# A change to a kernel

A Trainium2 kernel in raw Bass. Each change is traced through the code before it is run; then its result is given, and at the end why.

## The inputs

From the reference program:

~~~python
D_MODEL = 2048
BATCH = 1
SEQ = 256
DEPTH = 1
HEAD_DIM = 128
N_ATTN_HEADS = 8
ATTN_WIDTH = N_ATTN_HEADS * HEAD_DIM
N_CONV_GROUPS = 8
CONV_CH = N_CONV_GROUPS * HEAD_DIM
MIX_WIDTH = ATTN_WIDTH + CONV_CH
IN_COLS = 3 * ATTN_WIDTH + 2 * CONV_CH
CONV_K = 31
MOBA_BLOCK = 256
MOBA_TOPK = 3
Q_CHUNK = 128
D_FF = -(-8 * D_MODEL // (3 * 256)) * 256
N_MOD = 6
RMS_EPS = 1e-6
LN_EPS = 1e-5
NEG_INF = -1e30
CTX_LEN = 256
GRID_W = 64
N_MIXERS = 3
MIXER_NA = 0
MIXER_GMLP = 1
MIXER_CONV = 2
NA_HEADS = 16
HEAD_DIM_2 = D_MODEL // NA_HEADS
WIN_H = 8
WIN_W = 16
QROWS = 2
GM_WIDTH = 2 * D_MODEL
GM_GROUPS = 16
GM_GROUP_DIM = GM_WIDTH // GM_GROUPS
GM_CHUNK = 128
FFN_DIM = 5504
EPS = 1e-6
_drawn_inputs = setup_inputs
def setup_inputs(seed=0):
    out = dict(first_inputs(seed))
    for name, value in second_inputs(seed + 1).items():
        if name != "x":
            out[name + "_2"] = value
    return out
def setup_inputs(seed=0):
    import zlib
    import numpy as np
    out = dict(_drawn_inputs(seed))
    spreads = {}
    factors = {'mix_pre_g': 8.0,
     'mix_post_g': 8.0,
     'conv_b': 5.942,
     'conv_ln_g': 8.0,
     'conv_ln_b': 8.0,
     'ffn_pre_g': 7.252,
     'ffn_post_g': 8.0,
     'norm_mix_g_2': 8.0,
     'b_ada_2': 3.362,
     'na_q_g_2': 8.0,
     'na_k_g_2': 8.0,
     'na_rpb_2': 8.0,
     'ffn_conv_b_2': 42.974,
     'norm_ffn_g_2': 8.0}
    for name, (base, spread) in spreads.items():
        noise = np.random.default_rng([zlib.crc32(name.encode()), seed]).standard_normal(out[name].shape)
        drawn = base * np.exp(spread * noise) if base else spread * noise
        out[name] = __import__('jax').numpy.asarray(drawn.astype(out[name].dtype))
    for name, factor in factors.items():
        out[name] = (out[name] * factor).astype(out[name].dtype)
    return out
~~~

## The kernel

This version passes the check below. Parts that the changes do not touch are left out, as marked.

~~~python
from contextlib import ExitStack
import concourse.bass as bass
from concourse import mybir
F32 = mybir.dt.float32
F32R = mybir.dt.float32r
ALU = mybir.AluOpType
ACT = mybir.ActivationFunctionType
AX = mybir.AxisListType.X
P = 128
D = 2048
KD = D // P
SEQ = 256
NT = SEQ // P
HD = 128
C = 512
GH = C // HD
TILE = 1024
RING = 4
CT = KD * C // TILE
H1 = 8
TAPS = 31
# ... lines 22 to 27 left out
ROWS = SEQ // GRID
RPB_H, RPB_W = 15, 31
DR = 2 * ROWS - 1
# ... lines 31 to 35 left out
T_AG = 0
T_QKV1 = T_AG + 4 * CT
T_OUT1 = T_QKV1 + 6 * CT
T_FF1 = T_OUT1 + 2 * KD
# ... lines 40 to 46 left out
def program(nc, ins, out):
    ctx = ExitStack()
    with ctx:
        names = [0]
        base = -(-nc.sbuf_base // 64) * 64
        def at(name, shape, offset, dt=F32):
            return nc.alloc_sbuf_tensor_at(name, shape, dt, offset=base + offset)
        KB = 1024
        x = at("x", [P, NT, D], 0)
        tmp = at("tmp", [P, D], 16 * KB)
# ... lines 57 to 61 left out
        h_hi, h_lo = h_both[:, 0, :, :], h_both[:, 1, :, :]
# ... lines 63 to 72 left out
        PADT = TAPS - 1 + SEQ
        u_pad = at("u_pad", [P, H1, PADT], 144 * KB)
        causal = at("causal", [P, NT, SEQ], 154 * KB)
# ... lines 76 to 85 stand in the diff
        k_t = at("k_t", [P, GH, 2 * SEQ], E + 4 * KB)
        v_n = at("v_n", [P, 2 * NT, C], E + 12 * KB)
        p_t = at("p_t", [P, 2, C], E + 20 * KB)
        bias_t = at("bias_t", [P, 2, SEQ], E + 24 * KB)
        diag = at("diag", [P, 4, P], E + 24 * KB)
        ctx_n = [at("ctx_n0", [P, D], E + 8 * KB), at("ctx_n1", [P, D], E - 4 * KB)]
# ... lines 92 to 114 left out
        xn_t = at("xn_t", [P, KD, SEQ], E)
        h_f0 = at("h_f0", [P, 4, SEQ], 16 * KB)
        slots = [at(f"slot{n}", [P, 4, C], a) for n, a in
# ... lines 118 to 122 left out
        sums = at("sums", [P, C], E + 24 * KB)
# ... lines 124 to 129 left out
        ident = at("ident", [P, P], S0)
        ones = at("ones", [P, P], S0 + 512)
        vecs = at("vecs", [P, 112], S0 + 1024)
        cact = at("cact", [P, 48], S0 + 1472)
        fcw = at("fcw", [P, 4, 86], S0 + 1664)
        qg = at("qg", [P, HD], S0 + 3040)
        kg = at("kg", [P, HD], S0 + 3552)
        cols = at("cols", [P, 10, KD], S0 + 4064)
        stat = at("stat", [P, 64], S0 + 4704)
        eps_rms = at("eps_rms", [P, 1], S0 + 4960)
        eps_ln = at("eps_ln", [P, 1], S0 + 4992)
        pick = at("pick", [P, 32], S0 + 5024)
# ... lines 142 to 148 left out
        ps = ctx.enter_context(nc.psum_tensor("ps", [P, 8, C], F32))
        rows_d = nc.dram_tensor("rpb_rows", (GRID, H2 * DR, GRID), F32, kind="Internal").ap()
        skew_d = nc.dram_tensor("rpb_skewed", (GRID, H2 * DR, GRID), F32, kind="Internal").ap()
# ... lines 152 to 156 left out
        def sem(name):
            return ctx.enter_context(nc.semaphore(name))
        raw_landed = [sem(f"raw_landed{i}") for i in range(RING)]
        hi_ready = sem("hi_ready")
        lo_ready = sem("lo_ready")
        tile_used = sem("tile_used")
# ... lines 163 to 168 stand in the diff
        sel_ready = sem("sel_ready")
# ... lines 170 to 173 left out
        xt_used = sem("xt_used")
        hf_ready = sem("hf_ready")
# ... lines 176 to 178 left out
        vec_landed = sem("vec_landed")
        small_landed = sem("small_landed")
        x_landed = sem("x_landed")
# ... lines 182 to 188 left out
        tr_done = [sem(f"tr_done{i}") for i in range(2)]
        tr_free = [sem(f"tr_free{i}") for i in range(2)]
        pair_free = [sem(f"pair_free{i}") for i in range(3)]
        cact_ready = sem("cact_ready")
        ss_ready = sem("ss_ready")
        xn_ready = sem("xn_ready")
        hhi_ready = sem("hhi_ready")
        hlo_ready = sem("hlo_ready")
# ... lines 197 to 234 left out
        x_ready = sem("x_ready")
# ... lines 236 to 242 stand in the diff
                        ("end", 0)):
# ... lines 244 to 278 left out
        DVE_CONV_OPS = len(DVE_CONV) * TAPS
        def conv_operands(c, tap):
            return (ff[:, H1 + c, :], u_pad[:, c, tap:tap + SEQ],
                    cvec[:, 3 * H1 + c * TAPS + tap:3 * H1 + c * TAPS + tap + 1])
        def key_tiles(u, nkt):
# ... lines 284 to 304 stand in the diff
            return 3, (g - SH2_FIRST[0] if g in SH2_FIRST else g - SH2_LAST[0] + 8)
        def tile_before(g):
            return PAIRS_AFTER[(g - START_GROUPS) // 2]
        block = ctx.enter_context(nc.Block())
        @block.sync
        def _(sp):
            def tile_cols(T, j, w, j2, col, width=C):
                s = j % RING
                dst = raw[:, s, 0:2 * width].rearrange("p (k n) -> p k n", k=2)
                src = w.rearrange("(k p) n -> p k n", p=P)[:, 2 * j2:2 * j2 + 2, bass.ds(col, width)]
                sp.wait_ge(lo_ready, T + j + 1)
                sp.dma_start(dst, src).then_inc(raw_landed[s], 16)
            def tile_rows(T, j, w, row, half):
                s = j % RING
                src = w[bass.ds(row, P), half * TILE:(half + 1) * TILE]
# ... lines 320 to 324 left out
                sp.dma_start(raw[:, s, :], ins["w_in_tiles"][chunk * CT + j]).then_inc(raw_landed[s], 16)
            def unit(w, sec, n, row, half):
                src = w[bass.ds(row, P), sec * D + half * TILE:sec * D + (half + 1) * TILE]
                sp.wait_ge(ada_used, n + 1)
                sp.dma_start(ada[:, half, :], src).then_inc(ada_landed[half], 16)
            w_out1, w_gate, w_up1, w_down1 = (ins[k][0] for k in ("w_out", "w_gate", "w_up", "w_down"))
# ... lines 331 to 336 left out
            def mixer_tile(n):
                if n < START_TILES:
                    tile_in(n, ag_chunk(*((0, 0), (0, 1), (1, 0))[n % 3]), n // 3)
                elif n < T_QKV1:
                    tile_in(n, ag_chunk(1, 1), n - START_TILES)
                elif n < T_OUT1:
                    i, j = (n - T_QKV1) // (3 * CT), (n - T_QKV1) % (3 * CT)
                    tile_in(n, 2 * (j // CT) + i, j % CT)
# ... lines 345 to 361 stand in the diff
                    if j < CT:
# ... lines 363 to 479 left out
        def _(pool):
            steps = [0]
            def link(ins_):
                steps[0] += 1
                ins_.then_inc(pool_step, 1)
                pool.wait_ge(pool_step, steps[0])
# ... lines 486 to 494 left out
            pool.dma_start(ada_rows[4:28, :], ins["ada_b"].rearrange("a (r n) -> (a r) n", n=C)).then_inc(rows_landed, 16)
# ... lines 496 to 503 left out
            for c in range(4):
                link(pool.memset(pick_c[32 * c:32 * c + 1, :, c:c + 1], 1.0))
            pool.sem_inc(const_ready, 1)
            link(pool.memset(causal[:, :, :], 0.0))
# ... lines 508 to 534 stand in the diff
            lo_dr, lane = RPB_H // 2 - (ROWS - 1), GRID - 1 - RPB_W // 2
# ... lines 536 to 542 left out
            def broadcast_gate(row):
                for c in range(4):
# ... lines 545 to 552 stand in the diff
                if g in range(40, 48):
                    table_heads(2 * (g - 40))
                if g == 58:
                    pool.wait_ge(table_landed, 16 * H2)
                    link(pool.tensor_scalar(tab[:, :], tab[:, :], 1.0 / SCALE, None, ALU.mult))
            pool.wait_ge(acc_clear, 1)
            pool.dma_start(acc_s[0:1, :], ins["ada_b"][0:1, 4 * D:5 * D]).then_inc(scale_bias, 16)
            for k in range(KD):
                src = ins["ada_w"][0][k * P:(k + 1) * P, 4 * D:5 * D].rearrange("p (c n) -> p c n", c=2)
                if k < 2:
                    pool.wait_ge(group_done, GROUPS - 2 + k)
# ... lines 564 to 609 left out
            def unit_bias(i, u):
                c = u % 2
                pool.wait_ge(max_ready, i * PER_GROUP + (UNITS1 + u - 1))
                for r in range(2):
                    src = skew_d[:, bass.ds(i * (GH * DR) + (u // 2 * DR + ROWS - 1 - 2 * c - r), ROWS), :]
# ... lines 615 to 627 left out
        def _(act):
            steps = [0]
            def link(ins_):
                steps[0] += 1
                ins_.then_inc(act_step, 1)
                act.wait_ge(act_step, steps[0])
            def hi(T, j, sooner=0):
                s = j % RING
                act.wait_ge(raw_landed[s], T * (16 // RING) + 16 * (j // RING + 1))
                act.wait_ge(tile_used, T + (j + 1 - sooner))
                act.activation(w_hi[:, s, :], raw[:, s, :], ACT.Copy).then_inc(hi_ready, 1)
            def last_tile_hi(T, j):
                s = j % RING
                act.wait_ge(raw_landed[s], T * (16 // RING) + 16 * (j // RING + 1))
# ... lines 642 to 653 stand in the diff
                act.wait_ge(ss_ready, ss + 1)
                act.activation(stat[:, 36 + n % 4:37 + n % 4], stat[:, 32 + n % 4:33 + n % 4], ACT.Sqrt,
                               scale=1.0 / D, bias=eps_rms[:, :]).then_inc(std_ready, 1)
            def row_squares(ss, src, n, hold=None):
# ... lines 658 to 661 left out
            def modulated(n0, m_, s_, order, idx):
                (ts, k0, nk), b, n = order[s_], 1 - s_ % 2, n0 + s_
                w = len(ts) * P
                act.wait_ge(tr_done[b], m_ + s_ // 2 + 1)
                if n >= 2:
                    act.wait_ge(hlo_ready, n - 1)
# ... lines 668 to 670 left out
                s.then_inc(tr_free[b], 1)
            def ctx_modulated(e):
                for b in range(2):
                    act.wait_ge(tr_done[b], M["ctx"] + e + 1)
                    act.wait_ge(hlo_ready, 28 + 2 * e + b - 1)
                    for k in range(2):
                        kk = 4 * e + 2 * b + k
# ... lines 678 to 733 stand in the diff
                for t in range(NT):
# ... lines 735 to 737 left out
            def conv_products(times):
                for _ in range(times):
# ... lines 740 to 747 left out
                    for c in range(c0, c1):
                        dst, src, wv = conv_operands(c, tap)
                        if tap == 0:
                            s = act.activation(dst, src, ACT.Identity, scale=wv, bias=cvec[:, c:c + 1])
                        else:
                            s = act.activation(taps[:, a % 2, c - c0, :], src, ACT.Copy, scale=wv)
# ... lines 754 to 759 stand in the diff
                        act.dma_start(post1[32 * r:32 * r + 32, :],
                                      ins["mix_post_g"][0:1, r * C:(r + 1) * C].to_broadcast([32, C])).then_inc(post_landed, 16)
                    act.wait_ge(pair_free[0], 2)
                mixer_hi(START_TILES + n + 3)
# ... lines 764 to 766 left out
            def attention(U, Mb, nkt, head, beside, tight=False):
                def exp(u):
                    act.wait_ge(max_ready, U + (u + 1))
                    act.activation(prob_of(u, nkt), prob_of(u, nkt), ACT.Exp, scale=-1.0,
                                   bias=stat[:, u % 2:u % 2 + 1], accum_out=stat[:, 4 + u % 2:5 + u % 2]).then_inc(exp_ready, 1)
# ... lines 772 to 1070 left out
            def qkv2(i, shift=0, following=True):
# ... lines 1072 to 1074 left out
                def squares(b, n):
                    act.wait_ge(sq_read, SQ + n)
                    act.activation(p_t[:, :, :], ps[:, 2 * b:2 * b + 2, :], ACT.Square).then_inc(sq_ready, 1)
                    act.wait_ge(head_ss, i * 3 + (n + 1))
                    act.activation(stat[:, 16:24], stat[:, 8:16], ACT.Sqrt, scale=1.0 / HD,
                                   bias=eps_rms[:, :]).then_inc(head_std, 1)
# ... lines 1081 to 1175 left out
        def _(dve):
            steps = [0]
            def link(ins_, off=0):
                steps[0] += 1
                ins_.then_inc(dve_step, 1)
                dve.wait_ge(dve_step, off + steps[0])
            def lo(T, j):
                s = j % RING
                dve.wait_ge(hi_ready, T + (j + 1))
                dve.tensor_tensor(w_lo[:, s, :], raw[:, s, :], w_hi[:, s, :].bitcast(F32), ALU.subtract).then_inc(lo_ready, 1)
# ... lines 1186 to 1189 left out
            def unit(n, k, half, vec, acc, then_ctx=None):
# ... lines 1191 to 1193 left out
                ins_ = dve.scalar_tensor_tensor(out=a, in0=ada[:, half, :], scalar=cact[:, bass.ds(k + vec * KD, 1)],
                                                in1=a, op0=ALU.mult, op1=ALU.add)
                if then_ctx is not None:
                    a2 = then_ctx[:, half * TILE:(half + 1) * TILE]
                    ins_ = dve.scalar_tensor_tensor(out=a2, in0=ada[:, half, :], scalar=cact[:, bass.ds(k + 2 * KD, 1)],
# ... lines 1199 to 1228 left out
            def read_row(n, post=None):
                dve.wait_ge(row_summed, n)
                if post is not None:
                    ins_ = dve.tensor_tensor(gate_row[:, :], ps[:, 6, :], post[:, :], ALU.mult)
# ... lines 1233 to 1243 left out
            def split(n, b, m_, at_, f, hi_, lo_):
                dve.wait_ge(tr_free[b], m_)
                dve.tensor_copy(hi_[at_], f).then_inc(hhi_ready, 1)
                dve.wait_ge(hhi_ready, n + 1)
                dve.tensor_tensor(lo_[at_], f, hi_[at_].bitcast(F32), ALU.subtract).then_inc(hlo_ready, 1)
            def split_rows(n0, m_, s_, order):
                ts, k0, nk = order[s_]
                w = len(ts) * P
                split(n0 + s_, 1 - s_ % 2, m_ + s_ // 2 + 1, (slice(None), slice(k0, k0 + nk), slice(ts[0] * P, ts[0] * P + w)),
                      h_f[:, s_ % 2, 0:nk * w].rearrange("p (k n) -> p k n", k=nk), h_hi, h_lo)
            def split_ctx(e):
                for b in range(2):
                    k = 4 * e + 2 * b
                    split(28 + 2 * e + b, b, M["ctx"] + e + 1, (slice(None), slice(k, k + 2), slice(0, SEQ)),
# ... lines 1258 to 1282 stand in the diff
                dve.wait_ge(group_done, G1_ALL[-1] + 1)
                dve.tensor_tensor(ada_rows[:, :], ps[:, 6, :], post1[:, :], ALU.mult).then_inc(tr_free[0], 1)
            def second_shift():
# ... lines 1286 to 1318 stand in the diff
                if n == tile_before(SH2_LAST[-1]) + RING + 2:
                    second_shift()
                lo(T_AG, n)
            def conv_in(i, a, pair):
                dve.wait_ge(pair_free[1], i + 2)
                for t in range(NT):
                    s = dve.tensor_tensor(u_pad[:, i * GH + 2 * t:i * GH + 2 * t + 2, TAPS - 1:PADT],
# ... lines 1326 to 1332 stand in the diff
                mixer_lo(START_TILES + n + 3)
            conv_in(1, 4, 2)
            def softmax(U, Mb, nkt, bias, landed, beside, tight=False):
                def max_of(u):
# ... lines 1337 to 1339 left out
                    slots = 4 if nkt == NT else 2
                    if u >= slots:
                        dve.wait_ge(tr_done[b], Mb + ((u - slots) // 2 + 1))
# ... lines 1343 to 1357 left out
                for u in range(PER_GROUP):
# ... lines 1359 to 1364 left out
                    dve.tensor_scalar(pr, pr, stat[:, 6 + b:7 + b], None, ALU.mult).then_inc(p_ready, 1)
                    if not tight:
                        beside(u)
                    elif u + 1 < PER_GROUP:
                        max_of(u + 1)
# ... lines 1370 to 1375 stand in the diff
                    if taps_done[1] == len(CONV_ROUNDS):
# ... lines 1377 to 1387 left out
                    dve.tensor_tensor(dst, dst, taps[:, a % 2, 0:c1 - c0, :], ALU.add).then_inc(conv_add, 1)
            def conv_taps():
# ... lines 1390 to 1394 left out
                dst, src, wv = conv_operands(c, tap)
# ... lines 1396 to 1885 left out
        def _(pe):
# ... lines 1887 to 1892 left out
            def bank_free(b, m_):
                if not (isinstance(m_, int) and m_ == 0):
                    pe.wait_ge(tr_free[b], m_)
# ... lines 1896 to 2080 left out
                    tile(j, BOTH)
                    beside(j - RING)
# ... lines 2083 to 2116 stand in the diff
                slot, (sec, k) = slot_of(g), rows_of(g)
                b = int(sec == 3)
                if g == G1_ALL[0]:
                    pe.wait_ge(tr_free[b], M["a_g1"])
                    for c in range(4):
                        pe.matmul(ps[32 * c:32 * c + 1, 6 + b, :], pick_c[:, 0, c:c + 1], ada_rows[:, :], start=True, stop=False)
                if g == SH2_FIRST[0]:
                    pe.wait_ge(tr_free[b], M["a_g1"])
                    pe.matmul(ps[:, 6 + b, :], ident[:, :], ada_rows[:, :], start=True, stop=False)
                if g == SH2_LAST[0]:
                    pe.wait_ge(tr_free[b], M["a_sh2"])
                    pe.matmul(ps[:, 6 + b, :], ident[:, :], sums[:, :], start=True, stop=False)
                pe.wait_ge(slot_landed[slot], 16 * slot_uses(g))
                last = g in (SH2_FIRST[-1], G1_ALL[-1], SH2_LAST[-1])
                for r in range(4):
                    mm = pe.matmul(ps[32 * r:32 * r + 1, 6 + b, :], cact[:, k:k + 1], slots[slot][:, r, :],
                                   start=False, stop=last)
                    if last and r == 2:
                        mm.then_inc(tr_done[b], 1)
                mm.then_inc(group_done, 1)
            def pick_shift():
                pe.wait_ge(tr_free[1], M["a_sh2"] + 1)
                bank_free(0, M["a_sh2"])
                for k in range(4):
                    mm = pe.matmul(ps[:, 6, 4 * k:4 * k + 4], sums[:, k * P:(k + 1) * P], pick_c[:, 1, :],
                                   start=True, stop=True)
                mm.then_inc(tr_done[0], 1)
# ... lines 2144 to 2204 stand in the diff
                for g in range(START_GROUPS, GROUPS):
                    if tile_before(g) == n:
                        rows_group(g)
            def mixer_columns(n0, pair, use):
# ... lines 2209 to 2215 stand in the diff
            def attention(U, Mb, nkt, first, beside, tight=False, v_there=lambda: None):
# ... lines 2217 to 2221 left out
                def values(u):
                    pe.wait_ge(tr_free[u % 2], Mb + (u // 2 + 1))
# ... lines 2224 to 2287 left out
                    attention(0, M["att1a"], NT, qk_written, lambda u: columns_tile(T, 3 * CT, u, 2, USE2["q1"] + 1), v_there=v_written)
# ... lines 2289 to 2502 left out
            wide_chunk(T + 2 * CT, 0, 1, i + 1 + USE1["up2"], TAILC)
# ... lines 2504 to 2513 stand in the diff
    from concourse.bass_utils import run_bass_kernel_spmd
# ... lines 2515 to 2522 stand in the diff
        if a is None:
            a = np.ascontiguousarray(inputs[name])
        arrays[f"in_{name}"] = a
        ins[name] = nc.dram_tensor(f"in_{name}", a.shape, mybir.dt.from_np(a.dtype), kind="ExternalInput").ap()
    out = nc.dram_tensor("out", (1, SEQ, D), F32, kind="ExternalOutput").ap()
# ... lines 2528 to 2530 left out
~~~

## The check

Each version is built for the chip and then run in the instruction-level simulator with its race detector on. The run must end, and the outputs must be finite and agree with the reference within bounds. A version can fail by a data race, a semaphore race, a deadlock, NaN or inf, wrong values, a read of memory that it has not written, or a refusal by the build. The simulator fills memory that was never written with NaN and refuses most reads of bytes that still belong to an earlier tile.

## Change 1, to the kernel above

~~~diff
--- before.py
+++ after.py
@@ -76,10 +76,8 @@
         cvec = at("cvec", [P, 24 + H1 * TAPS], 156 * KB)
         mean1 = at("mean1", [P, P], 158 * KB)
         rstd_ln = at("rstd_ln", [P, SEQ], 159 * KB)
-        st_vec = at("st_vec", [112, P], 128 * KB)
-        st_c24 = at("st_c24", [24, P], 128 * KB + 512)
-        st_cw = at("st_cw", [TAPS, H1 * P], 129 * KB)
-        st_fc = at("st_fc", [86, 4, P], 133 * KB)
+        rstd_bc = at("rstd_bc", [P, SEQ], 196 * KB)
+        bias_c = at("bias_c", [P, 2, KD], 197 * KB)
         taps = at("taps", [P, 2, 4, SEQ], 168 * KB)
         E = 176 * KB
         q_t = at("q_t", [P, GH, SEQ], E)
@@ -163,6 +161,9 @@
         ada_landed = [sem(f"ada_landed{i}") for i in range(2)]
         slot_landed = [sem(f"slot_landed{i}") for i in range(5)]
         first_landed = [sem(f"first_landed{i}") for i in range(4)]
+        row_squared = sem("row_squared")
+        rstd_spread = sem("rstd_spread")
+        rstd_read = sem("rstd_read")
         group_done = sem("group_done")
         scale_landed = [sem(f"scale_landed{i}") for i in range(2)]
         scale_bias = sem("scale_bias")
@@ -236,7 +237,7 @@
         dve_step = sem("dve_step")
         act_step = sem("act_step")
         M, m = {}, 0
-        for name, n in (("vec", 2), ("start", 8), ("a_g1", 1), ("att1a", 4), ("a_sh2", 1),
+        for name, n in (("start", 8), ("a_g1", 1), ("att1a", 4), ("a_sh2", 1),
                         ("ln", 1), ("att1", 4), ("a_sc2", 1), ("x2", 5),
                         ("b_sh1", 1), ("b_sc1", 1), ("lat", 5), ("ctx", 4),
                         ("qkv2", 14), ("b_sh2", 1), ("qkv2b", 10), ("att2", 4), ("b_sc2", 1), ("x7", 5),
@@ -284,21 +285,20 @@
             return u % NT + 1 if nkt == NT else nkt
         def prob_of(u, nkt):
             return prob_1[:, u % 4, 0:key_tiles(u, nkt) * P] if nkt == NT else prob[:, u % 2, :]
-        QUARTERS = 4
+        EIGHTHS = 8
+        EC = D // EIGHTHS
         START_TILES = 3 * CT
-        START_GROUPS = 8 * QUARTERS
+        START_GROUPS = 4 * EIGHTHS
         GROUPS = START_GROUPS + 32
-        def sums_of(q):
-            return q % 2, q // 2
-        def sums_bank(q):
-            return q % 2, M["start"] + q // 2 * 2
+        def sums_bank(e):
+            return e % 2, M["start"] + e // 2 * 2
         def slot_of(g):
             return g % 4 if g < START_GROUPS else (0, 1, 4)[(g - START_GROUPS) % 3]
         def slot_uses(g):
-            return sum(slot_of(o) == slot_of(g) for o in range(4, g + 1))
+            return sum(slot_of(o) == slot_of(g) for o in range(0 if g < START_GROUPS else START_GROUPS, g + 1))
         SH2_FIRST, G1_ALL, SH2_LAST = range(START_GROUPS, START_GROUPS + 8), range(START_GROUPS + 8, START_GROUPS + 24), \
             range(START_GROUPS + 24, GROUPS)
-        PAIRS_AFTER = (20, 23, 27, 31, 33, 36, 39, 41, 43, 45, 47, 49, 64, 66, 68, 70)
+        PAIRS_AFTER = (24, 26, 28, 31, 33, 36, 39, 41, 43, 45, 47, 49, 64, 66, 68, 70)
         def rows_of(g):
             if g in G1_ALL:
                 return 2, g - G1_ALL[0]
@@ -345,17 +345,23 @@
                 else:
                     out_tile(T_OUT1, n - T_OUT1, w_out1, ORDER1)
             sp.dma_start(x[:, :, :], ins["x"][0].rearrange("(t p) d -> p t d", p=P)).then_inc(x_landed, 16)
+            def first_group(g):
+                if g >= 4:
+                    sp.wait_ge(group_done, g - 3)
+                sp.dma_start(slots[slot_of(g)][:, :, :], ins["ada_first"][g]).then_inc(first_landed[slot_of(g)], 16)
             for g in range(4):
-                sp.dma_start(slots[g][:, :, :], ins["ada_first"][g]).then_inc(first_landed[g], 16)
-            sp.wait_ge(x_landed, 16)
-            for n in range(T_FF1):
-                if RING <= n < 2 * RING:
-                    sp.wait_ge(group_done, n + 4)
-                elif 2 * RING <= n < 20:
-                    q, o = divmod(n - 2, 6)
-                    sp.wait_ge(group_done, 8 * q + (4, 5, 6, 7, 8, 10)[o])
-                elif n == 20:
-                    sp.wait_ge(group_done, START_GROUPS - 1)
+                first_group(g)
+            for n in range(3):
+                mixer_tile(n)
+            for e in range(1, EIGHTHS):
+                first_group(4 * e)
+                first_group(4 * e + 1)
+                mixer_tile(3 * e)
+                first_group(4 * e + 2)
+                first_group(4 * e + 3)
+                mixer_tile(3 * e + 1)
+                mixer_tile(3 * e + 2)
+            for n in range(START_TILES, T_FF1):
                 mixer_tile(n)
             def gate_up(T0, w_g, w_u, off):
                 def one(i, j):
@@ -508,27 +514,15 @@
             pool.affine_select(out=causal[:, :, :], in_=causal[:, :, :], compare_op=ALU.is_ge, fill=NEG, base=0,
                                pattern=[[P, NT], [-1, SEQ]], channel_multiplier=1).then_inc(const_ready, 1)
             def group(g):
-                slot = slot_of(g)
-                if g < START_GROUPS:
-                    src = ins["ada_first"][g]
+                slot, (sec, k) = slot_of(g), rows_of(g)
+                src = ins["ada_w"][0][k * P:(k + 1) * P, sec * D:(sec + 1) * D].rearrange("p (r n) -> p r n", r=4)
+                if slot == 4 and g < START_GROUPS + 3:
+                    pool.wait_ge(hlo_ready, EIGHTHS)
+                elif g < START_GROUPS + 3:
+                    pool.wait_ge(group_done, START_GROUPS - 4 + slot + 1)
                 else:
-                    sec, k = rows_of(g)
-                    src = ins["ada_w"][0][k * P:(k + 1) * P, sec * D:(sec + 1) * D].rearrange("p (r n) -> p r n", r=4)
-                if g < START_GROUPS:
-                    pool.wait_ge(group_done, g - 3)
-                elif slot == 4 and g < START_GROUPS + 3:
-                    pool.wait_ge(hlo_ready, 8)
-                elif START_GROUPS <= g < START_GROUPS + 3:
-                    pool.wait_ge(group_done, START_GROUPS - 4 + slot + 1)
-                elif g >= START_GROUPS:
                     pool.wait_ge(group_done, g - 2)
                 pool.dma_start(slots[slot][:, :, :], src).then_inc(slot_landed[slot], 16)
-            for n, name in enumerate(("conv_b", "conv_ln_g", "conv_ln_b")):
-                pool.dma_start(st_c24[H1 * n:H1 * (n + 1), :], ins[name].rearrange("a (r n) -> (a r) n", n=P))\
-                    .then_inc(small_landed, 16)
-            pool.dma_start(st_cw[:, :], ins["conv_w"][0]).then_inc(small_landed, 16)
-            pool.dma_start(st_fc[:, 0:3, :], ins["ffn_conv_w_2"][0].rearrange("t (r n) -> r t n", n=P)).then_inc(small_landed, 16)
-            pool.dma_start(st_fc[:, 3, :], ins["ffn_conv_b_2"][0].rearrange("(r n) -> r n", n=P)).then_inc(small_landed, 16)
             pool.memset(u_pad[:, :, 0:TAPS - 1], 0.0).then_inc(const_ready, 1)
             link(pool.memset(tab[:, :], 0.0))
             rpb = ins["na_rpb_2"][0]
@@ -545,8 +539,12 @@
                     gates[0] += 1
                     pool.partition_broadcast(acc0[:, c * C:(c + 1) * C], row[32 * c:32 * c + 1, :]).then_inc(gate_ready, 1)
                     pool.wait_ge(gate_ready, gates[0])
-            for g in range(4, GROUPS):
+            pool.wait_ge(hlo_ready, EIGHTHS)
+            pool.dma_start(cvec[:, :], ins["conv_columns"]).then_inc(small_landed, 16)
+            for g in range(START_GROUPS, GROUPS):
                 group(g)
+                if g == START_GROUPS + 8:
+                    pool.dma_start(fcw[:, :, :], ins["ffn_conv_columns"]).then_inc(small_landed, 16)
                 if g == G1_ALL[-1] + 3:
                     pool.wait_ge(tr_free[0], M["a_g1"] + 1)
                     broadcast_gate(ada_rows)
@@ -642,12 +640,9 @@
                 act.activation(last_hi[:, s, :], raw[:, s, :], ACT.Copy).then_inc(hi_ready, 1)
             def chunk_wait(T, j):
                 act.wait_ge(tile_used, T + (j + RING))
+            act.dma_start(vecs[:, :], ins["vector_columns"]).then_inc(vec_landed, 16)
+            act.dma_start(bias_c[:, :, :], ins["first_bias_columns"]).then_inc(vec_landed, 16)
             act.wait_ge(const_ready, 1)
-            rows = ("c", "c_2", "c_ctx_2", "mix_pre_g", "ffn_pre_g", "norm_mix_g_2", "norm_ffn_g_2")
-            for n, name in enumerate(rows):
-                v = ins[name]
-                v = v.rearrange("(r n) -> r n", n=P) if len(v.shape) == 1 else v.rearrange("a (r n) -> (a r) n", n=P)
-                act.dma_start(st_vec[KD * n:KD * (n + 1), :], v).then_inc(vec_landed, 16)
             def squares(src, n):
                 act.activation(junk[:, :], src, ACT.Square, accum_out=stat[:, 32 + n % 4:33 + n % 4]).then_inc(ss_ready, 1)
             def std_of(ss, n):
@@ -678,56 +673,45 @@
                         s = act.activation(h_f[:, b, k * SEQ:(k + 1) * SEQ], ps[:, 6 + b, k * SEQ:(k + 1) * SEQ], ACT.Identity,
                                            scale=cols[:, 6, kk:kk + 1], bias=cols[:, 7, kk:kk + 1])
                     s.then_inc(tr_free[b], 1)
+            act.activation(stat[:, 60:61], ones[:, 0:1], ACT.Silu)
+            act.wait_ge(vec_landed, 32)
+            act.activation(cact[:, :], vecs[:, 0:48], ACT.Silu).then_inc(cact_ready, 1)
+            link(act.activation(stat[:, 63:64], ones[:, 0:1], ACT.Copy))
+            act.activation(stat[:, 60:61], stat[:, 63:64], ACT.Sqrt)
             act.wait_ge(x_landed, 16)
             squares(x[:, 1, :], 0)
-            act.wait_ge(tr_done[0], 1)
-            act.activation(cact[:, :], ps[:, 6, 0:48], ACT.Silu).then_inc(cact_ready, 1)
-            act.activation(vecs[:, :], ps[:, 6, 0:112], ACT.Copy).then_inc(tr_free[0], 2)
-            link(act.activation(stat[:, 63:64], ones[:, 0:1], ACT.Copy))
-            act.wait_ge(ss_ready, 1)
-            squares(x[:, 0, :], 1)
-            for t in range(NT):
-                std_of(t, t)
-            act.wait_ge(tr_done[1], 1)
-            act.activation(cvec[:, :], ps[:, 7, 0:24 + H1 * TAPS], ACT.Copy).then_inc(tr_free[1], 1)
-            act.wait_ge(tr_done[1], 2)
-            act.activation(fcw[:, :, :], ps[:, 7, 0:344].rearrange("p (t r) -> p t r", t=4), ACT.Copy).then_inc(tr_free[1], 1)
-            def evacuate_sums(q):
-                b, m_ = sums_bank(q)
-                act.wait_ge(group_done, 4 * q + 4)
+            std_of(0, 0)
+            act.wait_ge(row_squared, 1)
+            act.sem_inc(ss_ready, 1)
+            std_of(1, 1)
+            def evacuate_sums(e):
+                b, m_ = sums_bank(e)
+                act.wait_ge(group_done, 4 * e + 4)
                 act.activation(sums[:, :], ps[:, 6 + b, :], ACT.Copy).then_inc(tr_free[b], 1)
-            def start_hi(q):
-                for b in range(2):
-                    act.wait_ge(tr_free[b], M["start"] + 2 * q + 2)
-                for k in range(4 * q, 4 * q + 4):
+            def start_hi(e):
+                b, m_ = sums_bank(e)
+                act.wait_ge(tr_free[b], m_ + 2)
+                for k in range(2 * e, 2 * e + 2):
                     s = act.activation(h_hi[:, k, :], xn_t[:, k, :], ACT.Identity,
                                        scale=cols[:, 0, k:k + 1], bias=cols[:, 1, k:k + 1])
-                    if k % 2:
-                        s.then_inc(hhi_ready, 1)
+                s.then_inc(hhi_ready, 1)
             act.wait_ge(xt_used, 8)
-            for q in range(QUARTERS):
-                if q:
-                    hi(T_AG, 6 * q - 2)
-                    hi(T_AG, 6 * q - 1)
-                evacuate_sums(2 * q)
-                if q:
-                    hi(T_AG, 6 * q)
-                    hi(T_AG, 6 * q + 1)
-                evacuate_sums(2 * q + 1)
-                start_hi(q)
-                if q:
-                    hi(T_AG, 6 * q + 2)
-                    hi(T_AG, 6 * q + 3)
-                else:
-                    for n in range(RING):
-                        hi(T_AG, n)
+            for e in range(EIGHTHS):
+                if e:
+                    hi(T_AG, 3 * e)
+                evacuate_sums(e)
+                start_hi(e)
+                if e == 0:
+                    hi(T_AG, 0)
+                hi(T_AG, 3 * e + 1)
+                hi(T_AG, 3 * e + 2)
             def mixer_hi(n):
                 for last, b, dst in ((SH2_FIRST[-1], 1, sums), (SH2_LAST[-1], 1, sums)):
                     if n == tile_before(last) + RING + 1:
                         act.wait_ge(group_done, last + 1)
                         act.activation(dst[:, :], ps[:, 6 + b, :], ACT.Copy).then_inc(tr_free[b], 1)
                 hi(T_AG, n)
-            for n in range(START_TILES - 2, START_TILES + 3):
+            for n in range(START_TILES, START_TILES + 3):
                 mixer_hi(n)
             def sigmoid_of_g(tiles):
                 chunk_wait(T_AG, tiles)
@@ -754,6 +738,7 @@
                     s.then_inc(conv_prod, 1)
             sigmoid_of_g(START_TILES)
             act.wait_ge(const_ready, 6)
+            act.wait_ge(small_landed, 32)
             for n in range(CT):
                 if n == 4:
                     for r in range(4):
@@ -1258,25 +1243,33 @@
                           h_f[:, b, :].rearrange("p (k n) -> p k n", k=2), hc_hi, hc_lo)
             dve.wait_ge(const_ready, 2)
             dve.tensor_reduce(sel[:, :], ident[:, :].rearrange("p (a j) -> p j a", j=32), AX, ALU.add).then_inc(sel_ready, 1)
+            dve.wait_ge(vec_landed, 32)
+            link(dve.tensor_scalar(bias_c[:, 1, :], bias_c[:, 1, :], 1.0, None, ALU.add))
+            dve.wait_ge(x_landed, 16)
+            dve.tensor_tensor_reduce(tmp[:, :], x[:, 0, :], x[:, 0, :], 1.0, 0.0, ALU.mult, ALU.add, stat[:, 33:34])\
+                .then_inc(row_squared, 1)
             make_diag(0, 1)
             make_diag(1, 0)
+            dve.wait_ge(rstd_spread, 1)
+            dve.tensor_copy(rstd_bc[:, :], ps[:, 7, 0:SEQ]).then_inc(rstd_read, 1)
+            dve.wait_ge(rstd_read, 1)
             for n in range(8):
                 e, t = n // 2, 1 - n % 2
                 dve.wait_ge(xt_done, n + 1)
-                dve.tensor_copy(xn_t[:, 4 * e:4 * e + 4, t * P:(t + 1) * P],
-                                ps[:, n % 6, :].rearrange("p (k n) -> p k n", k=4)).then_inc(xt_used, 1)
+                dve.tensor_tensor(xn_t[:, 4 * e:4 * e + 4, t * P:(t + 1) * P],
+                                  ps[:, n % 6, :].rearrange("p (k n) -> p k n", k=4),
+                                  rstd_bc[:, t * P:(t + 1) * P].unsqueeze(1).to_broadcast([P, 4, P]), ALU.mult)\
+                    .then_inc(xt_used, 1)
             dve.wait_ge(xt_used, 8)
-            def shift_of(q):
-                b, m_ = sums_bank(q)
-                k = sums_of(q)[1] * 4
+            def first_cols(e):
+                b, m_ = sums_bank(e)
                 dve.wait_ge(tr_done[b], m_ + 2)
-                dve.tensor_copy(cols[:, 1, k:k + 4], ps[:, 6 + b, 0:4]).then_inc(tr_free[b], 1)
-            def scale_of(q):
-                b, m_ = sums_bank(q)
-                k = sums_of(q)[1] * 4
-                dve.wait_ge(tr_done[b], m_ + 2)
-                dve.scalar_tensor_tensor(out=cols[:, 0, k:k + 4], in0=ps[:, 6 + b, 0:4], scalar=1.0,
-                                         in1=vecs[:, 48 + k:48 + k + 4], op0=ALU.add, op1=ALU.mult)\
+                k = 2 * e
+                for o in range(2):
+                    dve.scalar_tensor_tensor(out=cols[:, 0, k + o:k + o + 1], in0=ps[:, 6 + b, 2 + o:3 + o],
+                                             scalar=bias_c[:, 1, k + o:k + o + 1], in1=vecs[:, 48 + k + o:48 + k + o + 1],
+                                             op0=ALU.add, op1=ALU.mult)
+                dve.tensor_tensor(cols[:, 1, k:k + 2], ps[:, 6 + b, 0:2], bias_c[:, 0, k:k + 2], ALU.add)\
                     .then_inc(tr_free[b], 1)
             def first_gate():
                 dve.wait_ge(post_landed, 64)
@@ -1286,33 +1279,29 @@
                 dve.wait_ge(tr_done[0], M["a_sh2"] + 1)
                 dve.tensor_copy(cols[:, 3, :].rearrange("p (c k) -> p k c", c=4),
                                 ps[:, 6, 0:16].rearrange("p (k c) -> p k c", c=4)).then_inc(tr_free[0], 1)
-            def start_lo(q):
-                for b in range(2):
-                    dve.wait_ge(tr_free[b], M["start"] + 2 * q + 2)
-                if q:
-                    dve.wait_ge(hlo_ready, 2 * q)
-                for k in range(4 * q, 4 * q + 4):
+            def start_lo(e):
+                b, m_ = sums_bank(e)
+                dve.wait_ge(tr_free[b], m_ + 2)
+                if e >= 2:
+                    dve.wait_ge(hlo_ready, e - 1)
+                for k in range(2 * e, 2 * e + 2):
                     dve.tensor_scalar(h_f0[:, k % 4, :], xn_t[:, k, :], cols[:, 0, k:k + 1], cols[:, 1, k:k + 1],
                                       ALU.mult, ALU.add).then_inc(hf_ready, 1)
-                for p_ in range(2):
-                    k = slice(4 * q + 2 * p_, 4 * q + 2 * p_ + 2)
-                    dve.wait_ge(hf_ready, 4 * q + 2 * p_ + 2)
-                    dve.wait_ge(hhi_ready, 2 * q + p_ + 1)
-                    dve.tensor_tensor(h_lo[:, k, :], h_f0[:, 2 * p_:2 * p_ + 2, :], h_hi[:, k, :].bitcast(F32),
-                                      ALU.subtract).then_inc(hlo_ready, 1)
-            for q in range(QUARTERS):
-                if q:
-                    for n in range(6 * q - 2, 6 * q + 2):
-                        lo(T_AG, n)
-                shift_of(2 * q)
-                scale_of(2 * q + 1)
-                start_lo(q)
-                if q:
-                    lo(T_AG, 6 * q + 2)
-                    lo(T_AG, 6 * q + 3)
-                else:
-                    for n in range(RING):
-                        lo(T_AG, n)
+                k = slice(2 * e, 2 * e + 2)
+                f = 2 * (e % 2)
+                dve.wait_ge(hf_ready, 2 * e + 2)
+                dve.wait_ge(hhi_ready, e + 1)
+                dve.tensor_tensor(h_lo[:, k, :], h_f0[:, f:f + 2, :], h_hi[:, k, :].bitcast(F32),
+                                  ALU.subtract).then_inc(hlo_ready, 1)
+            for e in range(EIGHTHS):
+                if e:
+                    lo(T_AG, 3 * e)
+                first_cols(e)
+                start_lo(e)
+                if e == 0:
+                    lo(T_AG, 0)
+                lo(T_AG, 3 * e + 1)
+                lo(T_AG, 3 * e + 2)
             def mixer_lo(n):
                 if n == tile_before(G1_ALL[-1]) + RING + 2:
                     first_gate()
@@ -1326,7 +1315,7 @@
                                           ps[:, a + t, :].rearrange("p (g n) -> p g n", g=2),
                                           nat_a[:, t, :].rearrange("p (g n) -> p g n", g=2), ALU.mult)
                 s.then_inc(pair_free[pair], 1)
-            for n in range(START_TILES - 2, START_TILES + 3):
+            for n in range(START_TILES, START_TILES + 3):
                 mixer_lo(n)
             conv_in(0, 0, 0)
             for n in range(CT):
@@ -1370,6 +1359,7 @@
                         beside(u + 1)
             off = [0]
             dve.wait_ge(const_ready, 6)
+            dve.wait_ge(small_landed, 32)
             taps_done = [0, 0, 0]
             def conv_sums(times):
                 for _ in range(times):
@@ -2083,34 +2073,30 @@
             lat = (h_hi, h_lo)
             con = (hc_hi, hc_lo)
             pe.wait_ge(const_ready, 2)
-            pe.wait_ge(vec_landed, 16 * 7)
-            pe.transpose(ps[:, 6, 0:112], st_vec[:, :], ident[0:112, 0:112]).then_inc(tr_done[0], 2)
             def group(g):
-                q, kg_ = g // 4, g % 4
+                e, sec, half = g // 4, g // 2 % 2, g % 2
                 slot = slot_of(g)
-                b, m_ = sums_bank(q)
-                if kg_ == 0:
+                b, m_ = sums_bank(e)
+                if g % 4 == 0 and e >= 2:
                     pe.wait_ge(tr_free[b], m_)
+                if g % 4 == 0 and e < 2:
                     pe.matmul(ps[:, 6 + b, :], ident[:, :], ada_rows[:, :], start=True, stop=False)
-                if g < 4:
-                    pe.wait_ge(first_landed[g], 16)
-                else:
-                    pe.wait_ge(slot_landed[slot], 16 * slot_uses(g))
-                for r in range(4):
-                    k = 4 * kg_ + r
-                    mm = pe.matmul(ps[32 * r:32 * r + 1, 6 + b, :], cact[:, k:k + 1], slots[slot][:, r, :],
-                                   start=False, stop=(kg_ == 3))
+                pe.wait_ge(first_landed[slot], 16 * slot_uses(g))
+                for r in range(8):
+                    k = 8 * half + r
+                    c = 32 * (r % 4)
+                    mm = pe.matmul(ps[c:c + 1, 6 + b, sec * EC:(sec + 1) * EC], cact[:, k:k + 1],
+                                   slots[slot][:, r // 2, r % 2 * EC:(r % 2 + 1) * EC],
+                                   start=(e >= 2 and g % 4 == 0 and r < 4), stop=(sec == 1 and half == 1 and r >= 4))
                 mm.then_inc(group_done, 1)
-            def pick_columns(q, after=0):
+            def pick_columns(e, after=0):
                 for _ in range(after):
                     yield
-                b, m_ = sums_bank(q)
-                sec, c = sums_of(q)
+                b, m_ = sums_bank(e)
                 pe.wait_ge(tr_free[b], m_ + 1)
-                for k in range(4):
-                    mm = pe.matmul(ps[:, 6 + b, k:k + 1], sums[:, k * P:(k + 1) * P],
-                                   pick[:, 4 * sec + c:4 * sec + c + 1], start=True, stop=True)
-                    if k == 3:
+                for o in range(4):
+                    mm = pe.matmul(ps[:, 6 + b, o:o + 1], sums[:, o * P:(o + 1) * P], pick[:, 28:29], start=True, stop=True)
+                    if o == 3:
                         mm.then_inc(tr_done[b], 2)
                     yield
             def rows_group(g):
@@ -2144,61 +2130,45 @@
             def x_columns(n0, n1):
                 for n in range(n0, n1):
                     e, t = n // 2, 1 - n % 2
-                    pe.wait_ge(xn_ready, n % 2 + 1)
                     if n >= 6:
                         pe.wait_ge(xt_used, n - 5)
                     for k in range(4):
-                        mm = pe.matmul(ps[:, n % 6, k * P:(k + 1) * P], x[:, t, (4 * e + k) * P:(4 * e + k + 1) * P],
-                                       diag[:, t, :], start=True, stop=True)
+                        mm = pe.transpose(ps[:, n % 6, k * P:(k + 1) * P], x[:, t, (4 * e + k) * P:(4 * e + k + 1) * P],
+                                          ident[:, :])
                     mm.then_inc(xt_done, 1)
             def start_tile(n, between=iter(())):
                 j = n // 3
                 if n % 3 == 0:
                     pe.wait_ge(hlo_ready, j + 1)
                 columns_tile(T_AG, n - j, j, n % 3, 0, between=between)
+            def all_of(products):
+                for _ in products:
+                    pass
+            pe.wait_ge(x_landed, 16)
+            x_columns(0, 6)
             pe.wait_ge(cact_ready, 1)
             pe.wait_ge(sel_ready, 1)
             pe.wait_ge(const_ready, 4)
             pe.wait_ge(rows_landed, 16)
-            def small_columns():
-                pe.wait_ge(small_landed, 16 * 6)
-                pe.transpose(ps[:, 7, 0:24], st_c24[:, :], ident[0:24, 0:24])
-                for g in range(H1):
-                    mm = pe.transpose(ps[:, 7, 24 + g * TAPS:24 + (g + 1) * TAPS], st_cw[:, g * P:(g + 1) * P],
-                                      ident[0:TAPS, 0:TAPS])
-                mm.then_inc(tr_done[1], 1)
-                bank_free(1, 1)
-                for t in range(4):
-                    mm = pe.transpose(ps[:, 7, t * 86:(t + 1) * 86], st_fc[:, t, :], ident[0:86, 0:86])
-                mm.then_inc(tr_done[1], 1)
-            def all_of(products):
-                for _ in products:
-                    pass
-            for kg_ in range(8):
-                group(kg_)
-                if kg_ < 3:
-                    x_columns(3 * kg_, min(3 * kg_ + 3, 8))
-                elif kg_ == 3:
-                    small_columns()
-                elif kg_ == 5:
-                    all_of(pick_columns(0))
-            all_of(pick_columns(1))
-            for q in range(1, QUARTERS):
-                n, g = 6 * q - 6, 8 * q
+            group(0)
+            pe.wait_ge(xn_ready, NT)
+            pe.matmul(ps[:, 7, 0:SEQ], ones[:, :], diag[:, 0:NT, :].rearrange("p t n -> p (t n)"), start=True, stop=True)\
+                .then_inc(rstd_spread, 1)
+            group(1)
+            x_columns(6, 8)
+            group(2)
+            group(3)
+            all_of(pick_columns(0))
+            pe.wait_ge(rstd_read, 1)
+            for e in range(1, EIGHTHS):
+                n, g = 3 * e - 3, 4 * e
+                start_tile(n)
                 group(g)
                 group(g + 1)
-                start_tile(n)
+                start_tile(n + 1)
                 group(g + 2)
                 group(g + 3)
-                start_tile(n + 1)
-                start_tile(n + 2)
-                group(g + 4)
-                group(g + 5)
-                start_tile(n + 3, pick_columns(2 * q, 10))
-                start_tile(n + 4)
-                group(g + 6)
-                group(g + 7)
-                start_tile(n + 5, pick_columns(2 * q + 1, 16))
+                start_tile(n + 2, pick_columns(e, 10))
             def mixer_rest(n):
                 if n == tile_before(SH2_LAST[-1]) + 2:
                     pick_shift()
@@ -2209,7 +2179,7 @@
                 for n in range(n0, n0 + CT):
                     columns_tile(T_AG, n0, n - n0, pair, use)
                     mixer_rest(n)
-            for n in range(6 * QUARTERS - 6, START_TILES):
+            for n in range(START_TILES - 3, START_TILES):
                 start_tile(n)
                 mixer_rest(n)
             mixer_columns(START_TILES, 1, 1)
@@ -2504,10 +2474,10 @@
             K = FF2 // P
             down_phase(T_DOWN2, F_DOWN2, K, M["end"], ((0, USE0["gate2"] + NCH), (1, USE1["up2"] + NCH)), (1, USE1["up2"] + NCH),
                        [(1, (K - 1) // RING, None), (-(-(K + 1) // RING), (2 * K - RING) // RING, None)], RING)
-_INS = ["x", "c", "ada_w", "ada_first", "ada_b", "mix_pre_g", "mix_post_g", "w_in_tiles", "conv_w", "conv_b", "conv_ln_g", "conv_ln_b",
-        "w_out", "ffn_pre_g", "ffn_post_g", "w_gate", "w_up", "w_down", "c_2", "ctx_2", "c_ctx_2", "norm_mix_g_2",
-        "norm_ffn_g_2", "w_ada_2", "b_ada_2", "na_w_qkv_2", "na_q_g_2", "na_k_g_2", "na_rpb_2", "na_w_o_2",
-        "ffn_w_up_2", "ffn_conv_w_2", "ffn_conv_b_2", "ffn_w_down_2"]
+_INS = ["x", "ada_w", "ada_first", "ada_b", "vector_columns", "first_bias_columns", "conv_columns", "ffn_conv_columns",
+        "mix_post_g", "w_in_tiles", "w_out", "ffn_post_g", "w_gate", "w_up", "w_down", "ctx_2",
+        "w_ada_2", "b_ada_2", "na_w_qkv_2", "na_q_g_2", "na_k_g_2", "na_rpb_2", "na_w_o_2",
+        "ffn_w_up_2", "ffn_w_down_2"]
 def kernel(**inputs):
     import numpy as np
     import concourse.bacc as bacc
@@ -2515,8 +2485,18 @@
     nc = bacc.Bacc("TRN2", target_bir_lowering=False, num_devices=1)
     arrays, ins = {}, {}
     ada_w, w_in = np.asarray(inputs["ada_w"])[0], np.asarray(inputs["w_in"])[0]
-    first = ada_w[:, :2 * D].reshape(4, 4, P, 2, 4, C)
+    first = ada_w[:, :2 * D].reshape(2, 8, P, 2, 8, D // 8)
+    def columns(*names):
+        return np.concatenate([np.asarray(inputs[k]).reshape(-1, P).T for k in names], axis=1)
+    conv_w = np.asarray(inputs["conv_w"])[0].reshape(TAPS, H1, P).transpose(2, 1, 0).reshape(P, H1 * TAPS)
+    ffn_w = np.asarray(inputs["ffn_conv_w_2"])[0].reshape(3, -1, P).transpose(2, 0, 1)
+    ffn_b = np.asarray(inputs["ffn_conv_b_2"]).reshape(1, -1, P).transpose(2, 0, 1)
     laid = {"ada_first": np.ascontiguousarray(first.transpose(4, 3, 0, 2, 1, 5)).reshape(32, P, 4, C),
+            "vector_columns": np.ascontiguousarray(columns("c", "c_2", "c_ctx_2", "mix_pre_g", "ffn_pre_g", "norm_mix_g_2",
+                                                           "norm_ffn_g_2")),
+            "first_bias_columns": np.ascontiguousarray(np.asarray(inputs["ada_b"])[0, :2 * D].reshape(2, KD, P).transpose(2, 0, 1)),
+            "conv_columns": np.ascontiguousarray(np.concatenate([columns("conv_b", "conv_ln_g", "conv_ln_b"), conv_w], axis=1)),
+            "ffn_conv_columns": np.ascontiguousarray(np.concatenate([ffn_w, ffn_b], axis=1)),
             "w_in_tiles": np.ascontiguousarray(w_in.reshape(CT, 2, P, 10, C).transpose(3, 0, 2, 1, 4)).reshape(10 * CT, P, TILE)}
     for name in _INS:
         a = laid.get(name)
~~~

### Trace

1. Hunks in order.
- SBUF map: `st_*` removed; `rstd_bc` (196 KB) and `bias_c` (197 KB) added.
- Semaphores `row_squared`, `rstd_spread`, `rstd_read` added; "vec" leaves `M`, so `M["start"]` = 0.
- Eighths replace quarters: `sums_bank`, `slot_uses`, and the head of `PAIRS_AFTER` become (24, 26, 28, 31, ...).
- SP: `first_group` loads on `first_landed`, interleaved with tiles.
- Pool: groups 32 to 63 only; `cvec` and `fcw` arrive by DMA on `small_landed`, the second inside the group loop.
- ACT: `vecs`, `bias_c` DMAs, Silu, new norm order, the eighths loop, and a `small_landed` wait of 32 before the `CT` loop.
- DVE: squares of row 0, `rstd_bc`, `first_cols`, `start_lo`, and the same `small_landed` wait.
- PE: groups with 256-column halves, transposes of `x`, the rstd matmul, and a new start loop.
- Host: new laid-out arrays and a new `_INS`.

2. Norm path. Is `stat[:, 33:34]` read before it is written? DVE's reduce increments `row_squared`. ACT runs `act.wait_ge(row_squared, 1)`, then `sem_inc(ss_ready, 1)`. `std_of(0, 0)` has already waited for 1, so the value goes to 2 only then, and `std_of(1, 1)` waits for 2. Closed. `tmp` (16 to 24 KB) shares bytes with `h_f0`, also written by DVE and much later. Where `junk` lies is left out.

3. Rstd spread. `ones.T @ diag` gives rstd of token (t, n) on every partition. Bank 7 is written after `xn_ready` 2 and read by DVE into `rstd_bc`. PE waits for `rstd_read` 1 before group 4 writes bank 7. `sums` and `diag` both lie at 200 KB, but ACT first writes `sums` after `xt_used` 8, which DVE reaches only after `rstd_spread`. Closed. Transposed `x` times `rstd_bc[:, t*P:...]` is the same product as before.

4. Transposes. n = 0 to 5 use banks 0 to 5. n = 6 waits for `xt_used` 1 and n = 7 for 2, and DVE can give both because the rstd matmul was issued earlier on PE. Closed.

5. Accumulation bits. For e = 2, group 8, r = 0 to 3 have `start=True` on partitions 0, 32, 64, 96, columns 0:256. The Trainium skill's PSUM page says this clears the whole bank in each written quadrant. r = 4 to 7 and group 9 then add. Group 10 writes columns 256:512 with clear bits, so it overwrites, and group 11 adds. Other partitions keep finite old data from the identity matmul of e = 0. `pick[:, 28:29]` must select partitions 0, 32, 64 and 96 alone; the lines that fill `pick` are left out.

6. Counts in banks 6 and 7. Per e, ACT adds 1 to `tr_free[b]` and DVE adds 1. e = 0: `m_` = 0, pick waits 1, `start_hi` waits 2. e = 4: `m_` = 4, waits 5 and 6. e = 7: `m_` = 6, ends at 8 = `M["a_g1"]`. `tr_done` rises by 2 per e and matches `m_ + 2`. Closed.

7. First slots. Group 4 on SP waits for `group_done` 1, so group 0 has read slot 0; `first_landed[0]` then goes to 32 and `slot_uses(4)` = 2. Group 31 waits for 28 and its use count is 8. Groups 32 (slot 0), 33 (slot 1), 34 (slot 4) count from 1 on `slot_landed`. Closed.

8. Start loop, e = 1. ACT: hi(3), evacuate(1) at `group_done` 8, start_hi(1), hi(4), hi(5). PE: tile 0, groups 4, 5, tile 1, groups 6, 7, tile 2 with the picks. DVE: lo(3), first_cols(1), start_lo(1), lo(4), lo(5). Tiles 0 to 2 need hi and lo of 0 to 2, issued in e = 0. SP's tile 3 comes after waits for groups 0 and 1. e = 7 has the same shape: tile 18 needs `hlo_ready` 7, given by start_lo(6). No cycle here. `h_f0` halves alternate, and e = 2 waits for `hlo_ready` 1. Closed.

9. `small_landed`. Two DMAs increment it, `cvec` and `fcw`, so 32 needs both. The removed wait was 16 * 6 for exactly six removed DMAs, which leaves no hidden contributor. When is `fcw` issued? Pool runs `group(g)` first, then `if g == START_GROUPS + 8:` starts it. START_GROUPS = 32, so Pool must pass group(39) and group(40). From g = 35 on the wait is `group_done` >= g - 2: 37 for group 39, 38 for group 40.

10. Who supplies `group_done` 37? Group 36 on PE. `tile_before(36)` = PAIRS_AFTER[2] = 28, so it follows tile 28. Groups 32 and 33 follow tile 24, and 34 and 35 follow tile 26. After tile 26 the value is 36.

11. Can PE reach tile 28? START_TILES = 24 and CT = 8. ACT issues `mixer_hi` for `range(START_TILES, START_TILES + 3)`: 24, 25, 26. It then runs `sigmoid_of_g(START_TILES)` (tile 23 used, met), `act.wait_ge(const_ready, 6)` and `act.wait_ge(small_landed, 32)`. `mixer_hi(START_TILES + n + 3)`, the call for 27, is inside the loop after that wait. Does another path give hi(27)? None is printed; the start loop ends at 23. DVE's lo(27) waits for `hi_ready`, so tiles 27 and 28 have no converted weights.

12. The cycle: ACT waits for `small_landed` 32. Pool stands before group(39), waiting for `group_done` 37. PE's group 36 stands behind tile 28. Tile 28 needs hi(28), which ACT issues after its wait. Does DMA timing help? `cvec` gives only 16, and `fcw` is never issued since Pool's wait precedes it on the same queue. The body of `columns_tile` is left out, but tile 28's products need the split that `hi` and `lo` make. The order is fixed on every schedule.

13. DVE's own wait for `small_landed` 32 comes after the mixer loop and adds nothing to the cycle. The host layouts agree with their reads: `vector_columns` is 7 * 16 = 112 columns, `conv_columns` 24 + 248 = 272, and `ffn_conv_columns` 4 by 86.

14. Weighing: the arithmetic and bank counts of the start close. Placement of `tmp` beside `junk`, of 196 KB, and column 28 of `pick` rest on unseen lines and are only possible faults. The `small_landed` wait closes a circle through Pool, PE and ACT on every schedule. The forecast is that the run stops around tile 27 with ACT, Pool, PE and DVE waiting.

Verdict before the run: it deadlocks (chance of passing: 4 in 100).

### Result

The version deadlocked.

~~~text
DeadlockException: Deadlock detected!
simulate(): machine quiescent with 50 timeline(s) still parked — deadlock:
  core 0 I-11916: parked on SemWait { wait: SyncWait { sync_type: semaphore, id: 105, ant_name: Some("lo_ready"), wait_mode: sem_ge_imm, wait_value: Some(32), wait_reg: None }, receive_overhead_ns: 29 }
  core 0 I-1193
~~~

## Trying a fix

Steps 9 to 12 found this circle through `small_landed`. The message, cut after its first timeline, shows `lo_ready` 32, likely missing `lo(27)`. The `fcw` load must be issued before Pool's gated groups.

~~~diff
--- before.py
+++ after.py
@@ -542,8 +542,7 @@
             pool.wait_ge(hlo_ready, EIGHTHS)
             pool.dma_start(cvec[:, :], ins["conv_columns"]).then_inc(small_landed, 16)
+            pool.dma_start(fcw[:, :, :], ins["ffn_conv_columns"]).then_inc(small_landed, 16)
             for g in range(START_GROUPS, GROUPS):
                 group(g)
-                if g == START_GROUPS + 8:
-                    pool.dma_start(fcw[:, :, :], ins["ffn_conv_columns"]).then_inc(small_landed, 16)
                 if g == G1_ALL[-1] + 3:
                     pool.wait_ge(tr_free[0], M["a_g1"] + 1)
~~~

Both loads now follow only `hlo_ready` 8, which the start loop supplies, so `small_landed` reaches 32 without any group after 31, and ACT goes on to `mixer_hi(27)`. The count stays at two DMAs, and `fcw` ends at S0 + 3040, exactly where `qg` begins. What remains is what the deadlock hid: column 28 of `pick`, a later overlap in left-out lines, or wrong values that only the final comparison shows. Chance of passing: 85 in 100.

The patched version passed the check.

The run confirms that `small_landed` reaches 32 in time and that the kernel then ends with right values; the patched version was not run on a chip. The patch cures the fault. It gives up the late `fcw` load: that DMA now stands before group 32 on Pool's queue instead of after group 40. By the code, a separate semaphore for `fcw`, waited for where `fcw` is first read, should also do, with both waits on `small_landed` lowered to 16; that was not run, and the lines that read `fcw` are left out. Naming `lo(27)` from `lo_ready` rested on a left-out initial credit, and was marked likely.

## Why change 1 failed

A wait for the full count of a semaphore is a wait for every DMA that feeds it, and for all that each DMA's issue stands behind. Pool's queue issues in program order, so a load inside the group loop inherits the `group_done` waits of the groups before it. Before the change the six small loads stood ahead of that loop, and PE waited for them during the start. By the code, the waits are real semaphore waits, so a chip would hang too (not run).

The trace in hindsight. The trace's forecast was right, and by the true cause. Steps 9 to 12 decided it, and the patched version, which moves only the `fcw` load, passes.

One detail of step 5 is false: "Other partitions keep finite old data from the identity matmul of e = 0". In columns 0 to 3 the later `pick_columns` matmuls of that bank had already overwritten it on all 128 partitions; the data is still finite.

Step 14's doubts about `junk`, the 196 KB region and column 28 of `pick` rested on left-out lines. The patched version keeps those lines and passes, so the simulator found no fault there.

To carry over. When one semaphore count covers several DMAs and one of them is moved behind other waits, as into a paced loop, find which engine's progress lets the queue reach that DMA, and check that the waiter of the full count does not have to run first.
